# A change to a kernel

A Trainium2 kernel in raw Bass for eight cores. Each change is traced through the code before it is run; then its result is given, and at the end why.

## The inputs

From the reference program:

~~~python
D_MODEL = 1024
BATCH = 1
SEQ = 512
DEPTH = 1
MEM_LEN = 256
HEAD_DIM = 64
N_FOX_HEADS = (D_MODEL // 2) // HEAD_DIM
N_MOBA_HEADS = (D_MODEL // 2) // HEAD_DIM
FOX_WIDTH = N_FOX_HEADS * HEAD_DIM
MOBA_WIDTH = N_MOBA_HEADS * HEAD_DIM
MIX_WIDTH = FOX_WIDTH + MOBA_WIDTH
IN_COLS = 3 * FOX_WIDTH + N_FOX_HEADS + 3 * MOBA_WIDTH
FOX_Q_BLOCK = 128
MOBA_BLOCK = 256
MOBA_TOP_K = 3
MOBA_Q_BLOCK = 32
N_CROSS_HEADS = 4
CROSS_HEAD_DIM = D_MODEL // N_CROSS_HEADS
D_FF = 128 * (-(-(8 * D_MODEL // 3) // 128))
CONV_WIDTH = 3
EPS = 1e-6
kernel_name = "hymba_fox_moba_convffn_layer"
_drawn_inputs = setup_inputs
def setup_inputs(seed: int = 0) -> dict:
    key = jax.random.key(seed)
    ks = jax.random.split(key, 24)
    f32 = jnp.float32
    nrm = lambda k, shape, s: jax.random.normal(k, shape, f32) * s
    gain = lambda k, shape: 1.0 + 0.02 * jax.random.normal(k, shape, f32)
    L = DEPTH
    return {
        "x": jax.random.normal(ks[0], (BATCH, SEQ, D_MODEL), f32),
        "mem": jax.random.normal(ks[1], (BATCH, MEM_LEN, D_MODEL), f32),
        "g_mix": gain(ks[2], (L, D_MODEL)),
        "w_in": nrm(ks[3], (L, D_MODEL, IN_COLS), D_MODEL ** -0.5),
        "b_forget": 3.0 + 0.5 * jax.random.normal(ks[4], (L, N_FOX_HEADS), f32),
        "g_fox": gain(ks[5], (L, FOX_WIDTH)),
        "g_moba": gain(ks[6], (L, MOBA_WIDTH)),
        "w_out": nrm(ks[7], (L, MIX_WIDTH, D_MODEL), MIX_WIDTH ** -0.5),
        "g_cross": gain(ks[8], (L, D_MODEL)),
        "g_mem": gain(ks[9], (L, D_MODEL)),
        "w_q_mem": nrm(ks[10], (L, D_MODEL, D_MODEL), D_MODEL ** -0.5),
        "w_kv_mem": nrm(ks[11], (L, D_MODEL, 2 * D_MODEL), D_MODEL ** -0.5),
        "w_o_mem": nrm(ks[12], (L, D_MODEL, D_MODEL), D_MODEL ** -0.5),
        "g_ffn": gain(ks[13], (L, D_MODEL)),
        "w_up": nrm(ks[14], (L, D_MODEL, 2 * D_FF), D_MODEL ** -0.5),
        "conv_w": nrm(ks[15], (L, CONV_WIDTH, D_FF), CONV_WIDTH ** -0.5),
        "conv_b": nrm(ks[16], (L, D_FF), 0.02),
        "w_down": nrm(ks[17], (L, D_FF, D_MODEL), D_FF ** -0.5),
        "g_final": gain(ks[18], (D_MODEL,)),
    }
def setup_inputs(seed=0):
    import zlib
    import numpy as np
    out = dict(_drawn_inputs(seed))
    spreads = {}
    factors = {'g_fox': 5.136,
     'g_moba': 5.024,
     'g_cross': 8.0,
     'g_mem': 8.0,
     'g_ffn': 4.792,
     'conv_b': 7.341,
     'g_final': 2.907}
    for name, (base, spread) in spreads.items():
        noise = np.random.default_rng([zlib.crc32(name.encode()), seed]).standard_normal(out[name].shape)
        drawn = base * np.exp(spread * noise) if base else spread * noise
        out[name] = __import__('jax').numpy.asarray(drawn.astype(out[name].dtype))
    for name, factor in factors.items():
        out[name] = (out[name] * factor).astype(out[name].dtype)
    return out
~~~

## The kernel

This version passes the check below. Parts that the changes do not touch are left out, as marked.

~~~python
from contextlib import ExitStack, contextmanager
import numpy as np
import concourse.bass as bass
from concourse import mybir
F32 = mybir.dt.float32
F32R = mybir.dt.float32r
I32 = mybir.dt.int32
ALU = mybir.AluOpType
ACT = mybir.ActivationFunctionType
AX_X = mybir.AxisListType.X
P = 128
NCORES = 8
EPS = 1e-6
BIG = 1.0e30
FLT_MAX = 3.0e38
SEQ, D, MEM = 512, 1024, 256
HD = 64
NH = 8
GW = NH * HD
FF = 2816
TAPS = 3
NX, XD = 4, 256
OWN = SEQ // NCORES
CARRY = TAPS - 1
TOK = OWN + CARRY
KT, NT, MT, FT = D // P, SEQ // P, MEM // P, FF // P
NPAIR = GW // P
CH = 1024
NBLK = 6
LAST_F = FF - 512 * (NBLK - 1)
W_IN = 12
MEMK0 = 2 * W_IN
MEMV0 = MEMK0 + KT
WO0 = MEMV0 + 2
MEMV1 = WO0 + 8
WQ0 = MEMV1 + 2
MEMV2 = WQ0 + 8
XO0 = MEMV2 + 4
UP0 = XO0 + 8
DN0 = UP0 + 8 * (NBLK - 1) + 4
NW = DN0 + FT
KQ_ORDER = [[("K", 0), ("K", 1), ("K", 2)] + [("Q", j) for j in range(KT // 2)] + [("K", 3)],
            [("K", p) for p in range(NPAIR)] + [("Q", j) for j in range(KT // 2)]]
def kq_chunk(kind, g, i):
    return W_IN * g + KQ_ORDER[g].index((kind, i))
XO_ORDER = [(j, half) for j in range(NX - 2) for half in range(2)] + \
           [(j, half) for half in range(2) for j in (NX - 2, NX - 1)]
DN_J = FT // 2
DN_ORDER = [(j, half) for j in range(DN_J - 2) for half in range(2)] + \
           [(j, half) for half in range(2) for j in (DN_J - 2, DN_J - 1)]
DN_END = [(DN_J - 1, half) for half in range(2)]
def memv_chunk(c):
    return (MEMV0, MEMV1, MEMV2, MEMV2 + 2)[c]
CUT_CHUNKS = sorted({kq_chunk("K", g, p) for g in range(2) for p in range(NPAIR)} |
                    {W_IN * g + 8 + i for g in range(2) for i in range(4)} | set(range(MEMK0, MEMV0)) |
                    {memv_chunk(c) + i for c in range(4) for i in range(2)} |
                    {UP0 + 8 * b + kk for b in range(NBLK) for kk in range(4)})
DIRECT = set(range(NW)) - set(CUT_CHUNKS)
USE_ORDER = list(range(MEMV0)) + list(range(WO0, WO0 + 8)) + [MEMV0, MEMV0 + 1] + list(range(WQ0, WQ0 + 8)) + \
            [MEMV1, MEMV1 + 1] + list(range(MEMV2, MEMV2 + 2)) + list(range(XO0, XO0 + 4)) + \
            [MEMV2 + 2, MEMV2 + 3] + list(range(XO0 + 4, NW))
USED = [USE_ORDER.index(c) + 1 for c in range(NW)]
def ring_order():
    k3 = kq_chunk("K", 0, 3)
    order = [("xT", 0), ("w", 0)] + [("xT", i) for i in range(1, 4)] + \
            [("w", 1), ("xs", 0), ("xs", 1), ("w", 2), ("xs", 2), ("xs", 3), ("w", 3), ("w", 4), ("w", k3)]
    for c in [c for c in range(5, NW) if c != k3]:
        order += {W_IN + 2: [("ms", 0)], W_IN + 3: [("ms", 1)], W_IN + 4: [("mT", 0)], W_IN + 5: [("mT", 1)]}.get(c, [])
        order.append(("w", c))
    return order
RING = ring_order()
NRING = len(RING)
RPOS = {e: r for r, e in enumerate(RING)}
CUT = [e[0] in ("xT", "mT") or e[0] == "w" and e[1] not in DIRECT for e in RING]
HALVED = (("xT", 0), ("w", 0), ("xT", 1))
def pieces(e):
    return 2 if e[0] == "xT" or e == ("w", 0) else 1
SPLITS = [sum(cut * pieces(e) for e, cut in zip(RING[:r + 1], CUT)) for r in range(NRING)]
SPLITS[0] = SPLITS[1] = SPLITS[2]
ROUNDS = SPLITS
X_PIECE = [1, 3, 4, 5] + [SPLITS[RPOS[("xT", k // 2)]] - 1 + k % 2 for k in range(4, KT)]
W0_PIECE = [2, 6]
SQUARED = [sum(e[0] in ("xs", "ms") for e in RING[:r + 1]) for r in range(NRING)]
RAW = 8
HL = 4
OPENING = {("w", MEMV0 + 1): ("X", 2), ("w", WO0 + 1): ("T", 2), ("w", WO0 + 3): ("K", 4), ("w", WQ0 + 2): ("H", 8),
           ("w", MEMV2 + 2): ("V", 2), ("w", XO0 + 4): ("S", 1), ("w", UP0 + 4): ("G", 2), ("w", UP0 + 8): ("F", 2),
           ("w", UP0 + 16): ("M", 4)}
SLOT_KIND = ["R"] * RAW + [kind for kind, n in OPENING.values() for _ in range(n)]
SLOTS = len(SLOT_KIND)
FIRST_OF = {kind: e for e, (kind, _) in OPENING.items()}
def free_after(e):
    if e[0] != "w":
        return -1
    return USED[e[1]] + 0.5 if e[1] in DIRECT else USED[e[1]] - 3
def ring_slots():
    slots, uses, before = [], [], []
    free, last = {s: s - 2 * RAW for s in range(RAW)}, {}
    n = RAW
    for r, e in enumerate(RING):
        for s in range(n, n + OPENING.get(e, ("", 0))[1]):
            free[s], n = -1, s + 1
        s = min(free, key=lambda s: (free[s], s)) if r >= RPOS[("w", W_IN)] else r % RAW
        before.append(last.get(s))
        last[s] = r
        slots.append(s)
        uses.append(slots.count(s))
        free[s] = free_after(e)
        if SLOT_KIND[s] == "T":
            del free[s]
    return slots, uses, before
SLOT, USE, BEFORE = ring_slots()
def cut_slots():
    slots, last = {}, {}
    for i, c in enumerate(CUT_CHUNKS):
        slots[c] = i % HL
        last[c] = CUT_CHUNKS[i - HL] if i >= HL else None
    return slots, last
CUT_SLOT, CUT_BEFORE = cut_slots()
UNITS = []
for _g in range(2):
    UNITS += [("K", _g, p) for p in range(NPAIR)] + [("V", _g, 0, 0)]
    UNITS += [("V", _g, 0, i) for i in range(1, NT)] + [("V", _g, 1, i) for i in range(NT)]
UNITS += [("MK", m) for m in range(KT)]
UNITS += [("MV", c, i) for c in range(4) for i in range(MT)]
UPOS = {u: n for n, u in enumerate(UNITS)}
HI_UNITS = [sum(u[0] in ("K", "MK") for u in UNITS[:n + 1]) for n in range(len(UNITS))]
K_UNITS = [sum(u[0] in ("K", "MK") for u in UNITS[:n + 1]) for n in range(len(UNITS))]
def next_cut(c):
    return next((n for n in CUT_BEFORE if CUT_BEFORE[n] == c), None)
def last_chunk(u):
    if u[0] == "K":
        return kq_chunk(*u)
    if u[0] == "V" and u[3] == NT - 1:
        return W_IN * u[1] + 8 + 2 * u[2] + 1
    if u[0] == "MK":
        return MEMK0 + u[1]
    if u[0] == "MV" and u[2] == MT - 1:
        return memv_chunk(u[1]) + 1
    return None
PLAIN = [sum(last_chunk(u) is None for u in UNITS[:n + 1]) for n in range(len(UNITS))]
def first_steps():
    pe, ew, late = [], [], []
    seen = RPOS[("w", 2)]
    def cut_chunk(c):
        nonlocal seen
        for r in range(seen + 1, RPOS[("w", c)] + 1):
            if RING[r][0] != "w":
                ew.append(RING[r])
            elif RING[r][1] not in DIRECT:
                ew.append(("W", RING[r][1]))
        seen = max(seen, RPOS[("w", c)])
    def cut_after(c):
        n = next_cut(c)
        if n is not None and n < MEMV1:
            cut_chunk(n)
    def unit(u, chunks=()):
        pe.append(u)
        ew.append(u)
        for c in chunks:
            cut_after(c)
        if u[0] in ("K", "MK"):
            ew.append((u[0] + "L",) + u[1:])
        ew.extend(late)
        late.clear()
    def attend(*steps):
        for s in steps:
            pe.append(s)
            ew.append(s)
            if s[0] == "S":
                ew.append(("N", s[1]))
            if s[0] == "Y":
                late.append(("YS", s[1]))
    def group(g, tail):
        c0 = W_IN * g
        S, T, Y = (lambda t: ("S", 5 * g + t)), (lambda t: ("T", 5 * g + t)), (lambda p: ("Y", NPAIR * g + p))
        if g == 0:
            pe.extend([("K", 0, 1), ("K", 0, 2), ("RX",)] + [("Q", 0, j) for j in range(KT // 2)])
            ew.extend([("RX",), ("K", 0, 0), ("K", 0, 1), ("KL", 0, 0), ("KL", 0, 1)])
            cut_chunk(kq_chunk("K", 0, 3))
            ew.append(("K", 0, 2))
            cut_chunk(W_IN - 4)
            ew.append(("KL", 0, 2))
            cut_chunk(W_IN - 3)
            ew.extend([("C0",), ("QS", 0), ("C1",)])
            unit(("K", 0, 3))
        else:
            for p in range(NPAIR):
                if p >= 2:
                    cut_after(c0 + p)
                unit(("K", g, p))
                if p < len(tail):
                    attend(*tail[p])
                cut_after(c0 + p)
                if p == 2:
                    ew.append(("MN",))
            ew.append(("MS",))
            pe.extend([("Q", g, j) for j in range(KT // 2)])
            cut_after(c0 + 4)
            ew.append(("QS", g))
        ew.append(("QT", g))
        if g:
            cut_after(c0 + 5)
        unit(("V", g, 0, 0))
        if g == 0:
            ew.extend([("C2",), ("C3",)])
        steps = [[S(0)], [S(1)], [T(0), S(2)], [T(1)], [Y(0), S(3)], [T(2)], [T(3), S(4)], [Y(1), T(4)], [Y(2)], [Y(3)]]
        if g == 0:
            steps.insert(0, [])
        for n in range(2 * NT - 1):
            c, i = divmod(n + 1, NT)
            unit(("V", g, c, i), (c0 + 8 + 2 * c, c0 + 9 + 2 * c) if i == NT - 1 else ())
            if (g, n) == (1, 1):
                pe.append(("RM",))
                ew.append(("RM",))
            attend(*steps.pop(0))
            if (g, n) == (0, 0):
                cut_chunk(W_IN - 2)
                cut_chunk(W_IN - 1)
        return steps
    tail = group(1, group(0, []))
    tail = [[tail[0][0]], [tail[0][1]], tail[1], [], tail[2]]
    for m in range(KT):
        unit(("MK", m))
        if m < len(tail):
            attend(*tail[m])
        cut_after(MEMK0 + m)
        if m == KT - 1:
            pe.append(("YN",))
            ew.append(("YN",))
    return pe, ew
def hymba_layer(nc, stream, own, own_t, small, const, g_final, out):
    with ExitStack() as ctx:
        def sb(name, shape, dt=F32):
            return ctx.enter_context(nc.sbuf_tensor(name, shape, dt))
        def sem(name):
            return ctx.enter_context(nc.semaphore(name))
        bank = [ctx.enter_context(nc.psum_tensor(f"bank{b}", [P, 512], F32)) for b in range(8)]
        PJ, SC, PT, YB = bank[0:3], bank[3:5], bank[5:7], bank[7]
        @contextmanager
        def in_turn():
            with ExitStack() as turn_ctx:
                yield lambda name, shape, dt=F32: turn_ctx.enter_context(nc.sbuf_tensor(name, shape, dt))
        raw = sb("raw", [P, 6, CH])
        w_h, w_l = sb("w_h", [P, HL, CH], F32R), sb("w_l", [P, HL, CH], F32R)
        vec = sb("vec", [P, 193])
        cst = sb("cst", [P, 665 + OWN])
        ident = cst[:, 0:P]
        pos, pos_c, keep, ones = cst[:, 128:129], cst[:, 129:130], cst[:, 130:131], cst[:, 136:137]
        h = sb("h", [P, D])
        h_t = sb("h_t", [P, KT, TOK])
        xot = sb("xot", [P, KT, TOK])
        qx_h, qx_l = sb("qx_h", [P, KT, TOK], F32R), sb("qx_l", [P, KT, TOK], F32R)
        y_f = sb("y_f", [P, KT, TOK])
        sq = sb("sq", [P, KT, TOK])
        ones_row = y_f[0:NH, :, :].rearrange("p k t -> p (k t)")[:, 0:SEQ]
        y_sq, y_acc = sq[:, 0, :], sq[:, 1:3, :]
        ones_all = sb("ones_all", [P, P])
        r_q = sb("r_q", [P, TOK])
        nmax = sb("nmax", [P, 4])
        CLOW, CPACK = 32, 48
        ZLOW = 32
        def carried(t, d, hh):
            return t[d, :, 2 * hh:2 * hh + 2]
        def carried_low(t, d, hh):
            return t[d, :, CLOW + 2 * hh:CLOW + 2 * hh + 2]
        def carried_of(t, p):
            return t[:, :, :].rearrange("p a b -> p (a b)")[:, CPACK * p:CPACK * (p + 1)]
        k_s = sb("k_s", [P, 2, SEQ])
        r_spread = k_s[:, 0, :]
        lg = sb("lg", [P, 2, SEQ])
        with ExitStack() as early:
            wf = early.enter_context(nc.sbuf_tensor("wf", [P, KT, ZLOW + NH], F32R))
        pr = sb("pr", [P, 2, SEQ])
        prx = lg[:, :, :].rearrange("p a b -> p (a b)")
        fz = [lg[0:NH, 0, :], lg[0:NH, 1, :], pr[0:NH, 0, :], pr[0:NH, 1, :]]
        minima, sums, inv_s = sb("minima", [P, 16]), sb("sums", [P, 16]), sb("inv_s", [P, 16])
        S_X, S_MEM, S_H1, S_H2, S_FIN = range(5)
        ss, ms, mh, rm = (sb(n, [P, 5, 8]) for n in ("ss", "ms", "mh", "rm"))
        NEWTON = 3
        rs = sb("rs", [P, 5, NEWTON + 1, 8])
        halves = sb("halves", [P, 3])
        r_x, r_g, r_dup = sb("r_x", [P, 1]), sb("r_g", [P, 1]), sb("r_dup", [P, 1])
        with in_turn() as sbt:
            q_f = sbt("q_f", [P, NPAIR, TOK])
            q_h, q_l = sbt("q_h", [P, NPAIR, P], F32R), sbt("q_l", [P, NPAIR, P], F32R)
            qc = sbt("qc", [P, NPAIR, CPACK + 4], F32R)
            c_hl = sbt("c_hl", [P, SEQ], F32R)
            s_low = sbt("s_low", [16, SEQ])
            f_mask, dist = sbt("f_mask", [P, SEQ]), sbt("dist", [P, SEQ])
            fc_mask, mc_bias = sbt("fc_mask", [16, SEQ]), sbt("mc_bias", [16, SEQ])
            m_bias = sbt("m_bias", [P, 2, SEQ])
            pt = sbt("pt", [P, 2, NT, 2 * TOK])
            pc = sbt("pc", [P, NT, 16])
        more_h = sb("more_h", [P, 8, CH])
        with in_turn() as sbt:
            sel = sbt("sel", [P, 528 + CPACK - 16], F32R)
            r_row = sbt("r_row", [P, SEQ + MEM])
        with in_turn() as sbt:
            xp_f = sbt("xp_f", [P, 2 * NX, TOK])
        with in_turn() as sbt:
            gf = sbt("gf", [P, D])[0:OWN, :]
        sb("past_r_row", [P, 1328])
# ... lines 304 to 331 left out
        V_MIX, V_MEM, V_Y, V_CROSS, V_FFN, V_CW, V_CB, V_B, V_WF = 0, 8, 16, 24, 32, 40, 106, 128, 129
        def col(k):
            return vec[:, k:k + 1]
# ... lines 335 to 373 left out
        PE_STEPS, EW_STEPS = first_steps()
        FINAL = (slice(0, 512), slice(512, 768), slice(768, D))
        def flat(t):
            return t[:, :, :].rearrange("p a b -> p (a b)")
        def cut_slot(c):
            return w_h[:, CUT_SLOT[c], :], w_l[:, CUT_SLOT[c], :]
        def w_view(c, kind):
            n = {"F": P, "V": 256, "T": 512}[kind]
            return tuple(w.rearrange("p (k n) -> p k n", n=n) for w in cut_slot(c))
        def unit_done(eng, s):
            c = last_chunk(s)
            if c is None:
                eng.wait_ge(pj_done, PLAIN[UPOS[s]])
            else:
                eng.wait_ge(used, USED[c])
        def chunk_ready(eng, c):
            if c in DIRECT:
                entry_landed(eng, RPOS[("w", c)])
            else:
                eng.wait_ge(split, SPLITS[RPOS[("w", c)]])
        def entry(r):
            s = SLOT[r]
            views = [raw[:, n, :] for n in range(6)] + [more[:, n, :] for n in (6, 7)] + \
                    [more_x[:, n, :] for n in range(2)] + [more_t[:, n, :] for n in range(2)] + \
                    [more[:, n, :] for n in range(4)] + [more_h[:, n, :] for n in range(8)] + \
                    [more[:, n, :] for n in (4, 5)] + [flat(k_s)] + [more_f[:, n, :] for n in (0, 2, 1, 3)] + \
                    [more_m[:, n, :] for n in range(4)]
            return views[s]
        def entry_landed(eng, r):
            eng.wait_ge(landed[SLOT[r]], 16 * USE[r])
        def round_w(act, c):
            r = RPOS[("w", c)]
            entry_landed(act, r)
            if CUT_BEFORE[c] is not None:
                act.wait_ge(used, USED[CUT_BEFORE[c]])
            nc.scalar.activation(cut_slot(c)[0], entry(r), ACT.Copy).then_inc(rounded, 1)
        def cut_w(dve, c):
            r = RPOS[("w", c)]
            dve.wait_ge(rounded, ROUNDS[r])
            o_h, o_l = cut_slot(c)
            nc.vector.tensor_tensor(o_l, entry(r), o_h.bitcast(F32), ALU.subtract).then_inc(split, 1)
        def inv_rms(dve, s, sums_in, rows, n, width, base=None):
            done = 0
            cols = [slice(e, e + 1) for e in range(n)] if n <= 2 else [slice(0, n)]
            def done_step(per_column):
                nonlocal done
                done += per_column * len(cols)
                dve.wait_ge(rms[s], done)
            for e in cols:
                x = sums_in[:, e]
                if base is None:
                    nc.vector.tensor_scalar(ms[0:rows, s, e], x, 1.0 / width, EPS, ALU.mult, ALU.add)\
                      .then_inc(rms[s], 1)
                    nc.vector.tensor_scalar(mh[0:rows, s, e], x, -0.5 / width, -0.5 * EPS, ALU.mult, ALU.add)\
                      .then_inc(rms[s], 1)
                else:
                    nc.vector.scalar_tensor_tensor(out=ms[0:rows, s, e], in0=x, scalar=1.0 / width, in1=base[0],
                                                   op0=ALU.mult, op1=ALU.add).then_inc(rms[s], 1)
                    nc.vector.scalar_tensor_tensor(out=mh[0:rows, s, e], in0=x, scalar=-0.5 / width, in1=base[1],
                                                   op0=ALU.mult, op1=ALU.add).then_inc(rms[s], 1)
            done_step(2)
            for e in cols:
                nc.vector.tensor_scalar(rs[0:rows, s, 0, e].bitcast(I32), ms[0:rows, s, e].bitcast(I32), -0.5,
                                        float(0x5f3759df), ALU.mult, ALU.add).then_inc(rms[s], 1)
            done_step(1)
# ... lines 439 to 454 left out
        RMS_DONE = 3 + 2 * NEWTON
# ... lines 456 to 473 left out
        def over(r, n):
            return r.unsqueeze(1).to_broadcast([P, n, r.shape[-1]])
        def tiles(b, n, w):
            return b[:, 0:n * w].rearrange("p (f t) -> p f t", t=w)
        def half_of(t, half):
            return t[:, 4 * half:4 * half + 4, :]
        def gains(at, half):
            return vec[:, at + 4 * half:at + 4 * half + 4].unsqueeze(2).to_broadcast([P, 4, TOK])
        def rinv(s, e, rows=P):
            return rs[0:rows, s, NEWTON, e:e + 1]
        block = ctx.enter_context(nc.Block())
        @block.sync
        def _(sp):
            sp.dma_start(vec[:, :], small).then_inc(vec_landed, 16)
            for r in range(NRING):
                if BEFORE[r] is not None:
                    if RING[BEFORE[r]][0] in ("xs", "ms"):
                        sp.wait_ge(squared, SQUARED[BEFORE[r]])
                    elif CUT[BEFORE[r]]:
                        sp.wait_ge(split, SPLITS[BEFORE[r]])
                    else:
                        sp.wait_ge(used, USED[RING[BEFORE[r]][1]])
                if RING[r] == FIRST_OF["X"]:
                    sp.wait_ge(used, MEMK0)
# ... lines 498 to 507 left out
                if RING[r] == FIRST_OF["M"]:
                    sp.wait_ge(used, USED[MEMV2 + 3])
                if RING[r] == FIRST_OF["G"]:
                    sp.wait_ge(xs_done, 1)
# ... lines 512 to 518 left out
                else:
                    sp.dma_start(entry(r), stream[r]).then_inc(landed[SLOT[r]], 16)
                if RING[r] == ("xs", 2):
                    sp.dma_start(h[0:TOK, :], own).then_inc(own_landed, 16)
                if RING[r] == ("xs", 3):
                    sp.dma_start(h_t[:, :, :], own_t).then_inc(ownt_landed, 16)
                    sp.dma_start(cst[:, :], const).then_inc(const_landed, 16)
# ... lines 526 to 552 left out
            def slope_bias(p):
                if p >= 2:
                    pool.wait_ge(lg_done, 5 + p)
                nc.gpsimd.tensor_scalar(m_bias[:, p % 2, :], dist[:, :], cst[:, 131 + p:132 + p], None, ALU.mult)\
                  .then_inc(mb_ready, 1)
            slope_bias(0)
            slope_bias(1)
            def put_carried(g, p):
                n = NPAIR * g + p
                pool.wait_ge(pt_put, 5 * g + 1)
                if n >= 2:
                    pool.wait_ge(y_done, n - 1)
                for hh in range(2):
                    nc.gpsimd.tensor_copy(pt[:, n % 2, :, TOK * hh + OWN:TOK * (hh + 1)],
                                          pc[:, :, 4 * p + 2 * hh:4 * p + 2 * hh + 2]).then_inc(pc_put, 1)
            def square_y(n):
                g, p = divmod(n, NPAIR)
                pool.wait_ge(y_out, n + 1)
                if p >= 2:
                    pool.wait_ge(y_summed, (NPAIR - 1) * g + p - 1)
                nc.gpsimd.tensor_tensor(y_acc[:, g, :] if p == 0 else y_sq, y_f[:, n, :], y_f[:, n, :],
                                        ALU.mult).then_inc(y_squared, 1)
                if p == 0:
                    return
                pool.wait_ge(y_squared, n + 1)
                nc.gpsimd.tensor_tensor(y_acc[:, g, :], y_acc[:, g, :], y_sq, ALU.add).then_inc(y_summed, 1)
# ... lines 579 to 595 left out
        def _(act):
# ... lines 597 to 600 left out
            def round_xt(i):
                r = RPOS[("xT", i)]
                for j in range(2):
                    k = 2 * i + j
                    if j == 0 and RING[r] in HALVED:
                        act.wait_ge(half_landed[r], 16)
                    else:
                        entry_landed(act, r)
                    nc.scalar.activation(x_h[:, k, :], entry(r)[:, j * SEQ:(j + 1) * SEQ], ACT.Copy,
                                         scale=col(V_MIX + k)).then_inc(rounded, 1)
                    if k in (0, 3):
                        round_w0(k // 3)
            def round_w0(n):
                if n:
                    entry_landed(act, 1)
                else:
                    act.wait_ge(half_landed[1], 16)
                part_ = slice(512 * n, 512 * (n + 1))
                nc.scalar.activation(cut_slot(0)[0][:, part_], entry(1)[:, part_], ACT.Copy).then_inc(rounded, 1)
            def square_rows(name, i):
                r = RPOS[(name, i)]
                entry_landed(act, r)
                s = S_X if name == "xs" else S_MEM
                if (name, i) == ("xs", 0):
                    act.wait_ge(cleared, 1)
                nc.scalar.activation(entry(r), entry(r), ACT.Square, accum_out=ss[:, s, i:i + 1]).then_inc(squared, 1)
            def round_mt(i):
                r = RPOS[("mT", i)]
                entry_landed(act, r)
                for j in range(4):
                    k = 4 * i + j
                    ins = nc.scalar.activation(m_h[:, k, :], entry(r)[:, j * MEM:(j + 1) * MEM], ACT.Copy,
                                               scale=col(V_MEM + k))
                ins.then_inc(rounded, 1)
            def exp_row(t):
                rows = 16 if t % 5 == 0 else P
                if rows == 16:
                    act.wait_ge(s_done, t + 1)
                    if t:
                        act.wait_ge(lg_done, 1)
                    nc.scalar.activation(s_low[:, :], SC[t % 2][CLOW:CLOW + 16, :], ACT.Copy).then_inc(s_low_put, 1)
                act.wait_ge(lg_done, t + 1)
                if t >= 2:
                    act.wait_ge(pt_turned, t - 1)
                nc.scalar.activation(pr[0:rows, t % 2, :], lg[0:rows, t % 2, :], ACT.Exp, scale=-1.0,
                                     bias=minima[0:rows, t:t + 1], accum_out=sums[0:rows, t:t + 1]).then_inc(p_exp, 1)
            for i in range(4):
                round_xt(i)
            round_w(act, 1)
            square_rows("xs", 0)
            square_rows("xs", 1)
            round_w(act, 2)
            square_rows("xs", 2)
            act.wait_ge(own_landed, 16)
            nc.scalar.activation(junk[0:TOK, :], h[0:TOK, :], ACT.Square, accum_out=ss[0:TOK, S_X, NT:NT + 1])\
              .then_inc(own_squared, 1)
            square_rows("xs", 3)
            act.wait_ge(z_done, 1)
            nc.scalar.activation(fz[1], YB[ZLOW:ZLOW + NH, :], ACT.Copy).then_inc(z_low, 1)
# ... lines 660 to 662 left out
            for s in EW_STEPS:
                kind = s[0]
                if kind == "W":
                    round_w(act, s[1])
                elif kind == "mT":
                    round_mt(s[1])
                elif kind == "ms":
                    square_rows("ms", s[1])
                elif kind == "RX":
                    act.wait_ge(r_turned, 1)
# ... lines 673 to 732 left out
            def square_half(half, ready, n, signal):
                act.wait_ge(ready, n)
                nc.scalar.activation(half_of(sq, half), half_of(h_t, half), ACT.Square).then_inc(signal, 1)
            def mv_put(c, i):
                unit_done(act, ("MV", c, i))
                if (c, i) == (0, 0):
                    act.wait_ge(used, USED[WO0 + 3])
                nc.scalar.activation(vm_f[:, i, 256 * c:256 * (c + 1)], PJ[UPOS[("MV", c, i)] % 3][:, 0:256], ACT.Copy,
                                     scale=rinv(S_MEM, i)).then_inc(vm_put, 1)
            def round_qx(half):
                act.wait_ge(used, USED[WQ0 + 4 * half + 3])
                nc.scalar.activation(half_of(qx_h, half), tiles((SC[1], PT[0])[half], 4, TOK), ACT.Copy).then_inc(qx_hi, 1)
            def xexp(hp):
                act.wait_ge(nmax_ready, hp + 1)
                for j in (2 * hp, 2 * hp + 1):
                    nc.scalar.activation(prx[0:TOK, j * MEM:(j + 1) * MEM], SC[hp][0:TOK, (j % 2) * MEM:(j % 2 + 1) * MEM],
                                         ACT.Exp, scale=r_x[0:TOK, :], bias=nmax[0:TOK, j:j + 1],
                                         accum_out=sums[0:TOK, 10 + j:11 + j]).then_inc(xp_exp, 1)
            def put_xp(hp):
                act.wait_ge(xp_turned, hp + 1)
                nc.scalar.activation(half_of(xp_f, hp), tiles((PT[1], YB)[hp], 4, TOK), ACT.Copy).then_inc(xp_put, 1)
# ... lines 754 to 790 left out
            def g_scale(b):
                act.wait_ge(used, USED[UP0 + 8 * b + 3])
                act.wait_ge(rg_ready, 1)
                if b >= 2:
                    act.wait_ge(g_turned, b - 1)
                w = 512 if b < NBLK - 1 else LAST_F
                nc.scalar.activation(g_tok[0:TOK, b % 2, 0:w], (SC[1], PT[0])[b % 2][0:TOK, 0:w], ACT.Copy,
                                     scale=r_g[0:TOK, :]).then_inc(g_scaled, 1)
            def u_scale(b):
                act.wait_ge(used, USED[UP0 + 8 * b + 7])
                act.wait_ge(rdup_ready, 2)
                if b >= 2:
                    act.wait_ge(u_turned, b - 1)
                nc.scalar.activation(u_tok[:, b % 2, 0:256], (PT[1], YB)[b % 2][:, 0:256], ACT.Copy, scale=r_dup[:, :])\
                  .then_inc(u_scaled, 1)
            def nf(b):
                return 4 if b < NBLK - 1 else LAST_F // P
            def keep_gates(b):
                n = nf(b)
                act.wait_ge(g_turned, b + 1)
                if b >= 2:
                    act.wait_ge(g_conv, b - 1)
                src = tiles(PJ[(0, 2)[b % 2]], n, TOK)
                nc.scalar.activation(g_t[:, b % 2, 0:n, CARRY:TOK], src[:, :, 0:OWN], ACT.Copy).then_inc(g_kept, 1)
                nc.scalar.activation(g_t[:, b % 2, 0:n, 0:CARRY], src[:, :, OWN:TOK], ACT.Copy).then_inc(g_kept, 1)
            def newest_tap(b):
                act.wait_ge(g_kept, 2 * (b + 1))
                if b >= 2:
                    act.wait_ge(hid_ready, b - 1)
                for f in range(nf(b)):
                    ins = nc.scalar.activation(g_c[:, b % 2, f, :], g_t[:, b % 2, f, CARRY:TOK], ACT.Identity,
                                               scale=col(V_CW + 2 * FT + 4 * b + f), bias=col(V_CB + 4 * b + f))
                ins.then_inc(g_tap2, 1)
            def silu(b):
                act.wait_ge(g_conv, b + 1)
                n = nf(b)
                nc.scalar.activation(g_c[:, b % 2, 0:n, :], g_c[:, b % 2, 0:n, :], ACT.Silu).then_inc(g_silu, 1)
# ... lines 828 to 856 left out
        def _(dve):
# ... lines 858 to 861 left out
            def cut_xt(i):
                r = RPOS[("xT", i)]
                for j in range(2):
                    k = 2 * i + j
                    dve.wait_ge(rounded, X_PIECE[k])
                    nc.vector.scalar_tensor_tensor(
                        out=x_l[:, k, :], in0=entry(r)[:, j * SEQ:(j + 1) * SEQ], scalar=col(V_MIX + k),
                        in1=x_h[:, k, :].bitcast(F32), op0=ALU.mult, op1=ALU.subtract).then_inc(split, 1)
                    if k in (0, 3):
                        cut_w0(k // 3)
            def cut_w0(n):
                dve.wait_ge(rounded, W0_PIECE[n])
                part_ = slice(512 * n, 512 * (n + 1))
                o_h, o_l = cut_slot(0)
                nc.vector.tensor_tensor(o_l[:, part_], entry(1)[:, part_], o_h[:, part_].bitcast(F32), ALU.subtract)\
                  .then_inc(split, 1)
            def cut_mt(i):
                r = RPOS[("mT", i)]
                dve.wait_ge(rounded, ROUNDS[r])
                for j in range(4):
                    k = 4 * i + j
                    ins = nc.vector.scalar_tensor_tensor(
                        out=m_l[:, k, :], in0=entry(r)[:, j * MEM:(j + 1) * MEM], scalar=col(V_MEM + k),
                        in1=m_h[:, k, :].bitcast(F32), op0=ALU.mult, op1=ALU.subtract)
                ins.then_inc(split, 1)
            def spread(s, n):
                nc.vector.tensor_copy(r_spread[:, 0:n * P].rearrange("p (i j) -> p i j", i=n),
                                      rs[:, s, NEWTON, 0:n].unsqueeze(2).to_broadcast([P, n, P]))\
                  .then_inc(r_spread_ready, 1)
            def k_cut(s, o_h, o_l, w):
                u = UPOS[s]
                dve.wait_ge(pj_hi, HI_UNITS[u])
                nc.vector.tensor_tensor(o_l, k_s[:, (K_UNITS[u] - 1) % 2, 0:w], o_h.bitcast(F32), ALU.subtract)\
                  .then_inc(pj_free, 1)
            def k_scale(s, w, at):
                u = UPOS[s]
                n = K_UNITS[u] - 1
                unit_done(dve, s)
                dve.wait_ge(r_row_ready, 2 if at else 1)
                if n >= 2:
                    prev = [v for v in UNITS if v[0] in ("K", "MK")][n - 2]
                    dve.wait_ge(pj_free, UPOS[prev] + 1)
                nc.vector.tensor_tensor(k_s[:, n % 2, 0:w], PJ[u % 3][:, 0:w], r_row[:, at:at + w], ALU.mult)\
                  .then_inc(k_scaled, 1)
            def v_cut(s, o_h, o_l, scale):
                u = UPOS[s]
                dve.wait_ge(pj_hi, HI_UNITS[u])
                nc.vector.scalar_tensor_tensor(out=o_l, in0=PJ[u % 3][:, 0:256], scalar=scale, in1=o_h.bitcast(F32),
                                               op0=ALU.mult, op1=ALU.subtract).then_inc(pj_free, 1)
            def logits(t):
# ... lines 912 to 927 left out
                nc.vector.tensor_tensor_reduce(lg[0:rows, t % 2, :], SC[t % 2][0:rows, :], add, 1.0, FLT_MAX,
                                               ALU.add, ALU.min, minima[0:rows, t:t + 1]).then_inc(lg_done, 1)
            nc.vector.memset(ss[:, S_X, :], 1.0).then_inc(cleared, 1)
            nc.vector.memset(ones_row, 1.0)
# ... lines 932 to 944 left out
            for s in EW_STEPS:
# ... lines 946 to 951 left out
                elif kind == "MS":
                    dve.wait_ge(pj_free, UPOS[("K", 1, NPAIR - 1)] + 1)
                    spread(S_MEM, MT)
                elif kind == "mT":
                    cut_mt(s[1])
                elif kind == "C0":
# ... lines 958 to 963 left out
                    dve.wait_ge(f_dve, 2)
                    nc.vector.tensor_scalar(fz[2], fz[3], vec[0:NH, V_B:V_B + 1], 0.0, ALU.add, ALU.min)\
                      .then_inc(f_dve, 1)
                elif kind == "C2":
# ... lines 968 to 984 left out
                elif kind == "QS":
                    g = s[1]
                    dve.wait_ge(used, USED[kq_chunk("Q", g, KT // 2 - 1)])
                    dve.wait_ge(rq_ready, 1)
                    if g == 1:
# ... lines 990 to 1027 left out
            def h1_part(g, half):
                n = 2 * g + half
                dve.wait_ge(used, USED[WO0 + 2 * n + 1])
                t, o = half_of(h_t, half), tiles(tmp[:, half, :], 4, TOK)
                if g == 1:
                    dve.wait_ge(h1_add, half + 1)
                nc.vector.tensor_tensor(o, tiles((SC, PT)[g][half], 4, TOK), over(r_y[:, g * TOK:(g + 1) * TOK], 4), ALU.mult)\
                  .then_inc(h1_scaled, 1)
                dve.wait_ge(h1_scaled, n + 1)
                nc.vector.tensor_tensor(t, t, o, ALU.add).then_inc(h1_add, 1)
            def with_gain(half, ready, n, gain, signal):
                dve.wait_ge(ready, n)
                nc.vector.tensor_tensor(half_of(a_f, half), half_of(h_t, half), gains(gain, half), ALU.mult)\
                  .then_inc(signal, 1)
            def low_qx(half):
                dve.wait_ge(qx_hi, half + 1)
                nc.vector.tensor_tensor(half_of(qx_l, half), tiles((SC[1], PT[0])[half], 4, TOK),
                                        half_of(qx_h, half).bitcast(F32), ALU.subtract).then_inc(qx_lo, 1)
            def xmax(hp):
                dve.wait_ge(xs_done, hp + 1)
                m = minima[0:TOK, 10 + 2 * hp:12 + 2 * hp]
                nc.vector.tensor_reduce(m, SC[hp][0:TOK, :].rearrange("p (a b) -> p a b", a=2), AX_X, ALU.max)\
                  .then_inc(xmax_ready, 1)
                dve.wait_ge(xmax_ready, hp + 1)
                dve.wait_ge(rx_ready, 1)
                nc.vector.tensor_scalar(nmax[0:TOK, 2 * hp:2 * hp + 2], m, r_x[0:TOK, :], -1.0, ALU.mult, ALU.mult)\
                  .then_inc(nmax_ready, 1)
            def norm_xp(hp):
                dve.wait_ge(xp_exp, 2 * hp + 2)
                nc.vector.reciprocal(inv_s[0:TOK, 10 + 2 * hp:12 + 2 * hp], sums[0:TOK, 10 + 2 * hp:12 + 2 * hp])\
                  .then_inc(xinv, 1)
                dve.wait_ge(xinv, hp + 1)
                for j in (2 * hp, 2 * hp + 1):
                    p = prx[0:TOK, j * MEM:(j + 1) * MEM]
                    ins = nc.vector.tensor_scalar(p, p, inv_s[0:TOK, 10 + j:11 + j], None, ALU.mult)
                ins.then_inc(xp_norm, 1)
            def put_ox(hp):
                dve.wait_ge(xv_done, hp + 1)
                nc.vector.tensor_copy(half_of(ox_f, hp), tiles((PT[0], SC[0])[hp], 4, TOK)).then_inc(ox_put, 1)
# ... lines 1067 to 1093 left out
            def h2_part(half):
                dve.wait_ge(used, USED[XO0 + (5, 7)[half]])
                t = half_of(h_t, half)
                nc.vector.tensor_tensor(t, tiles((PT[1], YB)[half], 4, TOK), t, ALU.add).then_inc(h2_add, 1)
# ... lines 1098 to 1106 left out
            def nf(b):
                return 4 if b < NBLK - 1 else LAST_F // P
            def last_u():
                b = NBLK - 1
                dve.wait_ge(u_turned, b - 1)
                dve.wait_ge(g_scaled, b + 1)
                nc.vector.tensor_scalar(u_tok[0:OWN, b % 2, 0:LAST_F], (SC[1], PT[0])[b % 2][0:OWN, LAST_F:2 * LAST_F],
                                        rinv(S_H2, 0, OWN), None, ALU.mult).then_inc(u_scaled, 1)
            def older_taps(b):
                dve.wait_ge(g_tap2, b + 1)
                for tap, signal in ((1, g_tap1), (0, g_conv)):
                    for f in range(nf(b)):
                        o = g_c[:, b % 2, f, :]
                        ins = nc.vector.scalar_tensor_tensor(out=o, in0=g_t[:, b % 2, f, tap:tap + OWN],
                                                             scalar=col(V_CW + tap * FT + 4 * b + f), in1=o,
                                                             op0=ALU.mult, op1=ALU.add)
                    ins.then_inc(signal, 1)
                    if tap:
                        dve.wait_ge(signal, b + 1)
# ... lines 1126 to 1150 left out
            def h_half(half):
                return h[0:OWN, half * 512:(half + 1) * 512]
            def add_packed(half):
                t = h_half(half)
                dve.wait_ge(used, NW - 3 + 2 * half)
                nc.vector.tensor_copy(t[:, 0:256], (SC[1], PT[1])[half][0:OWN, 0:256]).then_inc(o_mid, 1)
            def add_end(n):
                f = FINAL[n]
                dve.wait_ge(o_mid, 1 if n == 0 else 2)
                dve.wait_ge(o_part, 1 if n == 0 else 2)
                t, o = h[0:OWN, f], (YB, PT[0], PJ[1])[n][0:OWN, f.start % 512:(f.stop - 1) % 512 + 1]
                nc.vector.tensor_tensor(t, o, t, ALU.add).then_inc(o_add, 1)
            def gain(n):
                f = slice(256 * n, 256 * (n + 1))
                nc.vector.tensor_tensor(final[:, f], h[0:OWN, f], gf[:, f], ALU.mult).then_inc(gained, 1)
            def column(t, e):
                return t[0:OWN, S_FIN, e:e + 1]
# ... lines 1168 to 1179 left out
            for n in range(2):
                dve.wait_ge(sq3, n + 1)
                for t, w in ((ms, 1.0), (mh, -0.5)):
                    if n == 0:
                        nc.vector.tensor_scalar(column(t, 1), halves[0:OWN, 0:1], w / D, w * EPS, ALU.mult, ALU.add)\
# ... lines 1185 to 1190 left out
            dve.wait_ge(sq3, 3)
            inv_rms(dve, S_FIN, halves[0:OWN, 2:3], OWN, 1, D, (column(ms, 2), column(mh, 2)))
            nc.vector.scalar_tensor_tensor(out=h[0:OWN, 512:D], in0=h[0:OWN, 512:D], scalar=rinv(S_FIN, 0, OWN),
                                           in1=gf[:, 512:D], op0=ALU.mult, op1=ALU.mult).then_inc(final_dve, 1)
        @block.tensor
        def _(pe):
            def mm3(o, sh, sl, mh, ml, start, stop):
                nc.tensor.matmul(o, sl, mh, start=start, stop=False)
                nc.tensor.matmul(o, sh, ml, start=False, stop=False)
                return nc.tensor.matmul(o, sh, mh, start=False, stop=stop)
            def k_tile(c, o, a_h, a_l):
                chunk_ready(pe, c)
                wh, wl = w_view(c, "F")
                for k in range(KT):
                    last = mm3(o, wh[:, k, :], wl[:, k, :], a_h[:, k, :], a_l[:, k, :], k == 0, k == KT - 1)
                last.then_inc(used, 1)
                return last
            def v_tile(c, o, a_h, a_l, t, signal_used):
                for k in range(KT):
                    if k % 4 == 0:
                        chunk_ready(pe, c + k // 4)
                    wh, wl = w_view(c + k // 4, "V")
                    last = mm3(o, a_h[:, k, t], a_l[:, k, t], wh[:, k % 4, :], wl[:, k % 4, :], k == 0, k == KT - 1)
                    if signal_used and k == 3:
                        last.then_inc(used, 1)
                if signal_used:
                    last.then_inc(used, 1)
                return last
            def two_tiles(o, w, a, start, stop):
                for n in range(2):
                    f = slice(n * HD, (n + 1) * HD)
                    ins = nc.tensor.matmul(o[f, :], w[:, f], a, start=start, stop=stop)
                return ins
            def one_tile(o, w, a, start, stop):
                return nc.tensor.matmul(o, w, a, start=start, stop=stop)
            def feature_rows(c, o, a, k0, first, last_k, product):
                chunk_ready(pe, c)
                wt = entry(RPOS[("w", c)]).rearrange("p (k n) -> p k n", n=512)
                for j in range(2):
                    k = k0 + j
                    for f in range(4):
                        ins = product(o[:, f * TOK:(f + 1) * TOK], wt[:, j, f * P:(f + 1) * P], a[:, k, :],
                                        k == first and f == 0, k == last_k and f == 3)
                ins.then_inc(used, 1)
            def turn(o, src, rows):
                return nc.tensor.transpose(o, src, ident[0:rows, 0:rows])
            def turn_r(n, signal):
                pe.wait_ge(r_spread_ready, signal)
                for i in range(n):
                    last = turn(PT[0][:, i * P:(i + 1) * P], r_spread[:, i * P:(i + 1) * P], P)
                if n == NT:
                    last = turn(PT[1][:, 0:TOK], k_s[0:TOK, 1, 0:P], TOK)
                last.then_inc(r_turned, 1)
            def bank_free(u):
                if u >= 3:
                    if UNITS[u - 3][0] in ("K", "MK"):
                        pe.wait_ge(k_scaled, K_UNITS[u - 3])
                    elif UNITS[u - 3][0] == "MV":
                        pe.wait_ge(vm_put, u - 3 - UPOS[("MV", 0, 0)] + 1)
                    else:
                        pe.wait_ge(pj_free, u - 2)
# ... lines 1252 to 1287 left out
            def values(n):
                g, p = divmod(n, NPAIR)
                pe.wait_ge(pt_put, 5 * g + p + 2)
                pe.wait_ge(pc_put, 2 * (n + 1))
                pe.wait_ge(pj_free, UPOS[("V", g, p // 2, NT - 1)] + 1)
                pe.wait_ge(y_out, n)
                for k in range(NT):
                    for hh in range(2):
                        last = nc.tensor.matmul(YB[hh * HD:(hh + 1) * HD, 0:TOK], v_f[:, k, p * P + hh * HD:p * P + (hh + 1) * HD],
                                                pt[:, n % 2, k, hh * TOK:(hh + 1) * TOK], start=k == 0, stop=k == NT - 1)
                last.then_inc(y_done, 1)
            def unit(s):
# ... lines 1300 to 1304 left out
                elif s[0] == "MK":
                    pe.wait_ge(split, SPLITS[RPOS[("mT", 1)]])
                    last = k_tile(MEMK0 + s[1], o[:, 0:MEM], m_h, m_l)
                elif s[0] == "V":
                    _, g, c, i = s
                    last = v_tile(W_IN * g + 8 + 2 * c, o[:, 0:256], x_h, x_l, slice(i * P, (i + 1) * P), i == NT - 1)
                elif s[0] == "MV":
                    _, c, i = s
# ... lines 1313 to 1370 left out
            def wq(half, kk):
                pe.wait_ge(a1_full, kk // 2 + 1)
                feature_rows(WQ0 + 4 * half + kk, (SC[1], PT[0])[half], a_f, 2 * kk, 0, KT - 1,
                             one_tile if half else two_tiles)
            def xscores(hp):
                pe.wait_ge(qx_lo, hp + 1)
                for j in (2 * hp, 2 * hp + 1):
                    o = SC[hp][0:TOK, (j % 2) * MEM:(j % 2 + 1) * MEM]
                    for k in (2 * j, 2 * j + 1):
                        last = mm3(o, qx_h[:, k, :], qx_l[:, k, :], km_h[:, k, :], km_l[:, k, :], k == 2 * j, k == 2 * j + 1)
                last.then_inc(xs_done, 1)
            def turn_xp(hp):
                pe.wait_ge(xp_norm, hp + 1)
                for e in range(4):
                    last = turn((PT[1], YB)[hp][:, e * TOK:(e + 1) * TOK],
                                prx[0:TOK, hp * 512 + e * P:hp * 512 + (e + 1) * P], TOK)
                last.then_inc(xp_turned, 1)
            def xvalues(hp):
                pe.wait_ge(xp_put, hp + 1)
                pe.wait_ge(vm_put, 4 * (hp + 1))
                for e in range(4):
                    j = 2 * hp + e // 2
                    f = slice(j * XD + (e % 2) * P, j * XD + (e % 2 + 1) * P)
                    for t in range(MT):
                        last = two_tiles((PT[0], SC[0])[hp][:, e * TOK:(e + 1) * TOK], vm_f[:, t, f],
                                         xp_f[:, 2 * j + t, :], t == 0, t == MT - 1)
                last.then_inc(xv_done, 1)
            def wom(i):
                j, half = XO_ORDER[i]
                pe.wait_ge(ox_put, j // 2 + 1)
                feature_rows(XO0 + i, (PT[1], YB)[half], ox_f, 2 * j, 0, KT - 1, one_tile if i < 4 else two_tiles)
# ... lines 1402 to 1428 left out
            def own_rows(o, c, own, k0, last_k, first=None):
                chunk_ready(pe, c)
                w = entry(RPOS[("w", c)]).rearrange("p (k n) -> p k n", n=512)
                for j in range(2):
                    k = k0 + j
                    for a in range(2):
                        ins = nc.tensor.matmul(o[a * OWN:(a + 1) * OWN, 0:256], own(k), w[:, j, a * 256:(a + 1) * 256],
                                               start=k == first, stop=k == last_k)
                ins.then_inc(used, 1)
# ... lines 1438 to 1451 left out
            def ups(b):
                c0 = UP0 + 8 * b + 4
                if b >= 2:
                    pe.wait_ge(u_scaled, b - 1)
                for kk in range(4):
                    own_rows((PT[1], YB)[b % 2], c0 + kk, lambda k: a_f[:, k, 0:OWN], 2 * kk, KT - 1, 0)
            def nf(b):
                return 4 if b < NBLK - 1 else LAST_F // P
            def turn_g(b):
                pe.wait_ge(g_scaled, b + 1)
                if b >= 2:
                    pe.wait_ge(g_kept, 2 * (b - 1))
                for f in range(nf(b)):
                    last = turn(PJ[(0, 2)[b % 2]][:, f * TOK:(f + 1) * TOK], g_tok[0:TOK, b % 2, f * P:(f + 1) * P], TOK)
                last.then_inc(g_turned, 1)
            def turn_u(b):
                pe.wait_ge(u_scaled, b + 1)
                if b >= 2:
                    pe.wait_ge(hid_ready, b - 1)
                o = (PJ[1], SC[0])[b % 2]
                for f in range(2):
                    if b < NBLK - 1:
                        last = turn(o[:, f * P:(f + 1) * P], u_tok[:, b % 2, f * P:(f + 1) * P], P)
                    else:
                        last = turn(o[:, f * OWN:(f + 1) * OWN], u_tok[0:OWN, b % 2, f * P:(f + 1) * P], OWN)
                last.then_inc(u_turned, 1)
# ... lines 1478 to 1489 left out
            def residual(half):
                pe.wait_ge((g_scaled, u_scaled)[half], NBLK - 1)
                for kk in (0, 2, 1, 3):
                    a = kk // 2
                    nc.tensor.matmul((SC[1], PT[1])[half][a * OWN:(a + 1) * OWN, (kk % 2) * P:(kk % 2 + 1) * P],
                                     h_t[:, 4 * half + kk, 0:OWN], ident, start=kk % 2 == 0, stop=False)
            residual(0)
            residual(1)
            def down(c):
# ... lines 1499 to 1501 left out
                if (j, half) not in DN_END:
                    own_rows((SC[1], PT[1])[half], DN0 + c, lambda k: hid_f[:, k, :], k0, FT - 3)
                    return
                chunk_ready(pe, DN0 + c)
                w = entry(RPOS[("w", DN0 + c)]).rearrange("p (k n) -> p k n", n=512)
                for n, f in enumerate((slice(0, 256), slice(256, 512)) if half else (slice(0, 512),)):
                    o = (YB, PT[0], PJ[1])[half + n]
# ... lines 1509 to 1521 left out
def _tiles(w, rows, cols):
    a, b = rows
    return w[a * P:b * P, cols[0]:cols[1]].reshape(b - a, P, cols[1] - cols[0]).transpose(1, 0, 2).reshape(P, CH)
# ... lines 1525 to 1532 left out
    def mem_values(c):
        return [_tiles(w_kv, (4 * j, 4 * j + 4), (D + 256 * c, D + 256 * (c + 1))) for j in range(2)]
# ... lines 1535 to 1549 left out
def _constants(core):
# ... lines 1551 to 1568 left out
    c[:, 665:665 + OWN] = np.tile(np.eye(OWN, dtype=np.float32), (2, 1))
    return c
def kernel(x, mem, g_mix, w_in, b_forget, g_fox, g_moba, w_out, g_cross, g_mem, w_q_mem, w_kv_mem, w_o_mem,
# ... lines 1572 to 1574 left out
    x0, m0 = np.asarray(x)[0], np.asarray(mem)[0]
    first = lambda a: np.asarray(a)[0]
    chunks = _weights(first(w_in), first(w_kv_mem), first(w_out), first(w_q_mem), first(w_o_mem), first(w_up),
                      first(w_down))
    xt, mt = x0.T, m0.T
    entry = {"w": lambda i: chunks[i], "xs": lambda i: x0[i * P:(i + 1) * P], "ms": lambda i: m0[i * P:(i + 1) * P],
             "xT": lambda i: _tiles(xt, (2 * i, 2 * i + 2), (0, SEQ)),
             "mT": lambda i: _tiles(mt, (4 * i, 4 * i + 4), (0, MEM))}
    stream = np.ascontiguousarray(np.stack([entry[kind](i) for kind, i in RING]))
    columns = [np.asarray(a).reshape(-1, P) for a in (g_mix, g_mem, g_fox, g_moba, g_cross, g_ffn, conv_w, conv_b)]
# ... lines 1585 to 1593 left out
        before = x0[t0 - CARRY:t0] if core else x0[0:CARRY]
# ... lines 1595 to 1599 left out
    args = [nc.dram_tensor(n, a.shape, F32, kind="ExternalInput").ap() for n, a in in_maps[0].items()]
    out = nc.dram_tensor("out", (OWN, D), F32, kind="ExternalOutput").ap()
# ... lines 1602 to 1605 left out
~~~

## The check

Each version is built for the chip and then run in the instruction-level simulator with its race detector on. The run must end, and the outputs must be finite and agree with the reference within bounds. A version can fail by a data race, a semaphore race, a deadlock, NaN or inf, wrong values, a read of memory that it has not written, or a refusal by the build. The simulator fills memory that was never written with NaN and refuses most reads of bytes that still belong to an earlier tile.

## Change 1, to the kernel above

~~~diff
--- before.py
+++ after.py
@@ -65,7 +65,7 @@
     order = [("xT", 0), ("w", 0)] + [("xT", i) for i in range(1, 4)] + \
             [("w", 1), ("xs", 0), ("xs", 1), ("w", 2), ("xs", 2), ("xs", 3), ("w", 3), ("w", 4), ("w", k3)]
     for c in [c for c in range(5, NW) if c != k3]:
-        order += {W_IN + 2: [("ms", 0)], W_IN + 3: [("ms", 1)], W_IN + 4: [("mT", 0)], W_IN + 5: [("mT", 1)]}.get(c, [])
+        order += {W_IN + 2: [("ms", 0)], W_IN + 3: [("ms", 1)], W_IN + 4: [("mT", 0), ("mT", 1)]}.get(c, [])
         order.append(("w", c))
     return order
 RING = ring_order()
@@ -100,7 +100,7 @@
     for r, e in enumerate(RING):
         for s in range(n, n + OPENING.get(e, ("", 0))[1]):
             free[s], n = -1, s + 1
-        s = min(free, key=lambda s: (free[s], s)) if r >= RPOS[("w", W_IN)] else r % RAW
+        s = min(free, key=lambda s: (free[s], s)) if r >= RPOS[("w", MEMV0)] else r % RAW
         before.append(last.get(s))
         last[s] = r
         slots.append(s)
~~~

### Trace

1. Hunk 1, `ring_order`: ("mT", 1) moves from just before chunk W_IN+5 = 17 to just after ("mT", 0), before chunk 16. It touches RING, RPOS, CUT, SPLITS/ROUNDS and the host `stream` order. Hunk 2, `ring_slots`: the greedy choice of slot starts at RPOS[("w", 32)] instead of RPOS[("w", 12)]. It touches SLOT, USE, BEFORE, hence `landed[...]` and the release waits on the sync queue.

2. Ring positions. r0..r13 are xT0, w0, xT1, xT2, xT3, w1, xs0, xs1, w2, xs2, xs3, w3, w4, w7. Then w5 14, w6 15, w8..w11 16..19, w12 20, w13 21, ms0 22, w14 23, ms1 24, w15 25, mT0 26, mT1 27, w16 28, w17 29, and w(c) at c+12 up to w31 43, w32 44. Before the change r27 was w16 and r28 mT1. The host stacks `for kind, i in RING`, so contents follow the order.

3. Does the cutting order still match the SPLITS counts? `cut_chunk` walks RING, and w16..w19 are DIRECT, so they are skipped. After w15 the next cut is w20, from `cut_after(12)`: CUT_CHUNKS is 0,1,2,7,8..15,20..31,..., four apart. Old and new both emit mT0, mT1, W20. ACT and DVE therefore run identical step lists. The cumulative counts rise by one per mT in the same sequence, and `SPLITS[RPOS[("mT", 1)]]`, which MK waits on, still counts both pieces. SQUARED is unaffected: ms0 and ms1 still precede.

4. New slots for r20..r43 are r % 8, with BEFORE = r-8. First trips: w12 slot 4 after w4 (`used` >= 5); w13 slot 5 after w7 (split); ms0 slot 6 after w5 (used 6); w14 slot 7 after w6 (used 7); ms1 slot 0 after w8; w15 slot 1 after w9; mT0 slot 2 after w10; mT1 slot 3 after w11; w16 slot 4 after w12. Sync issues in order, so each must be released before a later entry is needed.

5. Can one of these waits close a cycle? Q chunks 3..6 are multiplied before any V unit, while w12 is cut only after V(0,0,3). w10 and w11 are cut after V(0,0,1), earlier than mT0 is needed. w12 and w13 are cut after V(0,0,3) and w14, w15 after V(0,1,3). w14 and w15 need only r23 and r25, already releasable. Nothing circular in this span.

6. Middle: w17 after w13, w18 after ms0 (`squared`), w19 after w14, w20 (r32) after ms1, w21 after w15, w22 (r34) after mT0 split, w23 (r35) after mT1 split. W20 comes after K(1,0), when all of those except the mT pieces are already cut; mT0 and mT1 are cut just before W20 and need only r26 and r27. W22 is placed before unit K(1,2), and mT0 was cut before W20. It also needs `used` of chunk 14, which PE gives from K(1,2), whose operands are already split.

7. Last: w24 (r36) after w16 `used` 17, w25 18, w26 19, w27 20. Those Q products precede V(1,...), and W24/W25 follow V(1,0,3). w28..w31 follow splits of w20..w23, done long before MK(0..3). This closes too.

8. Do two loads on one `landed` semaphore mix? Each reload waits for a split, square or `used` that follows the earlier entry's `entry_landed`, so the earlier 16 has fully arrived. USE counts per slot, giving an unambiguous 16*USE. The Trainium skill's DMA page asks for one semaphore per in-flight slot, and that holds. The in-place Square over ms0/ms1 ends before the `squared` increment, which the overwriting w18 and w20 loads wait on.

9. After r44: under greedy, w24..w31 replaced w16..w23 (free values 17.5 to 21), one per slot 0..7. Round robin leaves the same eight chunks in the same eight slots, permuted, with free values 22..29. Later choices are thus the old ones under a renaming of slots 0..7. Opened slots have number 8 upward and keep their waits, keyed by RING entry. Slots 0..7 are `raw` and more[6], more[7], in use from r6/r7 on.

10. What lies under `more` and m_h is left out, as are some sync waits; no guess is made. ACT/DVE order around the m_h writes is unchanged, and the mT1 load now waits for w11's split, with `used` >= 7 already awaited.

11. Weighing: riskiest is the in-order reload of w24 over DIRECT w16, closed by `sp.wait_ge(used, USED[RING[BEFORE[r]][1]])` with the Q products issued before the V units. No fault is found in the printed lines; the forecast is a pass, probably a little slower.

Verdict before the run: it passes the check (chance of passing: 93 in 100).

### Result

The version passed the check.

## Why change 1 passed

A near version deadlocked:

~~~text
DeadlockException: Deadlock detected!
simulate(): machine quiescent with 38 timeline(s) still parked — deadlock:
  Core 0: ACT waits for SP, SP waits for PE, PE waits for DVE, DVE waits for ACT.
  Core 0: ACT is stuck at I-568 (EventSemaphore, just before kernel.py:411): landed3 (Sem103) is 64 and must be >= 80. SP I-120 (DMACopy, kernel.py:522) would add 16, but SP is stuck at it; 4 more instructions would add to it.
  Core 0: SP is stuck at I-1
~~~

From that version to this one:

~~~diff
--- before.py
+++ after.py
@@ -66,5 +66,5 @@
             [("w", 1), ("xs", 0), ("xs", 1), ("w", 2), ("xs", 2), ("xs", 3), ("w", 3), ("w", 4), ("w", k3)]
     for c in [c for c in range(5, NW) if c != k3]:
-        order += {W_IN + 2: [("ms", 0)], W_IN + 3: [("ms", 1)], W_IN + 4: [("mT", 0)], W_IN + 5: [("mT", 1)]}.get(c, [])
+        order += {W_IN + 2: [("ms", 0)], W_IN + 3: [("ms", 1)], W_IN + 4: [("mT", 0), ("mT", 1)]}.get(c, [])
         order.append(("w", c))
     return order
@@ -91,8 +91,6 @@
 FIRST_OF = {kind: e for e, (kind, _) in OPENING.items()}
 def free_after(e):
-    if e[0] in ("xT", "xs"):
+    if e[0] != "w":
         return -1
-    if e[0] != "w":
-        return W_IN if e[0] == "ms" else USED[W_IN + 8] - 2.5
     return USED[e[1]] + 0.5 if e[1] in DIRECT else USED[e[1]] - 3
 def ring_slots():
@@ -103,5 +101,5 @@
         for s in range(n, n + OPENING.get(e, ("", 0))[1]):
             free[s], n = -1, s + 1
-        s = min(free, key=lambda s: (free[s], s)) if r >= RPOS[("w", W_IN)] else r % RAW
+        s = min(free, key=lambda s: (free[s], s)) if r >= RPOS[("w", MEMV0)] else r % RAW
         before.append(last.get(s))
         last[s] = r
~~~

The most exposed place is the reload ahead of W22 and W23. `first_steps` cuts them on ACT and DVE before units K(1,2) and K(1,3) (`if p >= 2: cut_after(c0 + p)`). PE issues the group-1 Q products, which raise `used` for w16 to 17, only after the K loop. So neither chunk can safely replace w16 to w19 where PE, before those products, waits for a DVE step that follows the cut.

The rule, from the code, is that sync issues loads in ring order and, where the replaced entry is a direct chunk, blocks on `sp.wait_ge(used, USED[RING[BEFORE[r]][1]])`.

Here `r % RAW` up to `("w", MEMV0)` places w22 (position 34) in slot 2 after mT0 and w23 (35) in slot 3 after mT1. Both mT pieces are cut just before W20.

The near version chose greedily from `W_IN` and gave mT0 and mT1 the value `USED[W_IN + 8] - 2.5` = 18.5. Slot 3, with w16 at 17.5, was then the lowest, and w22 was its fifth use. That is the message's landed3 at 64 needing 80: ACT waits for SP, SP for PE's `used`. The part of the message shown does not name PE's wait on DVE. The printed waits of K(1,2) and K(1,3) are met by steps before W22, while `values(3)` waits for `y_out` 3 and step Y(2) follows W22 on ACT and DVE.

Hunk 1 keeps w23 clear of w16. With round robin alone, w16 would sit at position 27, slot 3, and w23 at 35 would wait for it. Whether that would lock as well turns on PE waits that are left out (not run).

On a chip. No chip run of this version is shown, and a pass in the simulator leaves that open.

The trace in hindsight. The forecast was right. Step 6 decided it: w22 and w23 wait on the mT splits, and these precede W20. The recount agrees on positions 26 to 44, slots by `r % 8`, and free values 17.5 to 21 and 22 to 29. Step 11 ranks w24 over w16 as riskiest; the near run shows the w22 reload as the place that locks, which step 6 had already closed. Step 10 rests on left-out lines (`more`, m_h, some sync waits), and the pass settles that doubt for the simulator only. "Probably a little slower" is a guess that no printed result settles.

To carry over. When slot choice or entry order of an in-order load ring changes, list for each load the entry it replaces, and check that the release of that entry does not come after the step that needs the new load.
